# A change to a kernel

A Trainium2 kernel in Tile for eight cores. Each change is traced through the code before it is run; then its result is given, and at the end why.

## The inputs

From the reference program:

~~~python
D_MODEL = 1024
BATCH = 1
SEQ = 512
DEPTH = 1
GRID_W = 64
CTX_LEN = 256
RET_HEADS = 4
RET_QK = 128
RET_V = 256
RET_CHUNK = 128
RET_ROPE_BASE = 10000.0
MLA_HEADS = 8
MLA_NOPE = 64
MLA_ROPE = 32
MLA_V = 64
MLA_Q_RANK = 384
MLA_KV_RANK = 256
ROPE_BASE = 10000.0
Q_BLOCK = 128
D_FF = -(-8 * D_MODEL // (3 * 256)) * 256
IN_SPLITS = (RET_HEADS * RET_QK, RET_HEADS * RET_QK, RET_HEADS * RET_V, RET_HEADS * RET_V,
             MLA_Q_RANK, MLA_KV_RANK, MLA_ROPE, D_MODEL, D_MODEL)
IN_WIDTH = sum(IN_SPLITS)
LN_EPS = 1e-5
RMS_EPS = 1e-6
kernel_name = 'hybrid_retention_mla_prefix_dit_block'
_drawn_inputs = setup_float32
def setup_float32(seed: int = 0) -> dict:
    key = jax.random.key(0)
    ks = jax.random.split(key, 22)
    f32 = jnp.float32
    beta = (8.0 * DEPTH) ** -0.25
    def nrm(k, shape, scale):
        return jax.random.normal(k, shape, f32) * scale
    dec0 = jnp.log(jnp.exp2(5.0 + jnp.arange(RET_HEADS, dtype=f32)) - 1.0)
    return {
        'x': nrm(ks[0], (BATCH, SEQ, D_MODEL), 1.0),
        'c': nrm(ks[1], (BATCH, D_MODEL), 1.0),
        'ctx': nrm(ks[2], (BATCH, CTX_LEN, D_MODEL), 1.0),
        'c_ctx': nrm(ks[3], (D_MODEL,), 1.0),
        'w_ada': nrm(ks[4], (DEPTH, D_MODEL, 6 * D_MODEL), D_MODEL ** -0.5),
        'b_ada': nrm(ks[5], (DEPTH, 6 * D_MODEL), 0.02),
        'w_in': nrm(ks[6], (DEPTH, D_MODEL, IN_WIDTH), D_MODEL ** -0.5),
        'ret_decay_f': dec0 + nrm(ks[7], (DEPTH, RET_HEADS), 0.1),
        'ret_decay_b': dec0 + nrm(ks[8], (DEPTH, RET_HEADS), 0.1),
        'w_ret_o': nrm(ks[9], (DEPTH, RET_HEADS * RET_V, D_MODEL), beta * (RET_HEADS * RET_V) ** -0.5),
        'mla_q_norm': 1.0 + nrm(ks[10], (DEPTH, MLA_Q_RANK), 0.02),
        'w_uq': nrm(ks[11], (DEPTH, MLA_Q_RANK, MLA_HEADS * (MLA_NOPE + MLA_ROPE)), MLA_Q_RANK ** -0.5),
        'mla_kv_norm': 1.0 + nrm(ks[12], (DEPTH, MLA_KV_RANK), 0.02),
        'w_ukv': nrm(ks[13], (DEPTH, MLA_KV_RANK, MLA_HEADS * (MLA_NOPE + MLA_V)), MLA_KV_RANK ** -0.5),
        'w_mla_o': nrm(ks[14], (DEPTH, MLA_HEADS * MLA_V, D_MODEL), beta * (MLA_HEADS * MLA_V) ** -0.5),
        'w_out': nrm(ks[15], (DEPTH, D_MODEL, D_MODEL), beta * D_MODEL ** -0.5),
        'ln1_g': 1.0 + nrm(ks[16], (DEPTH, D_MODEL), 0.02),
        'ln1_b': nrm(ks[17], (DEPTH, D_MODEL), 0.02),
        'w_gu': nrm(ks[18], (DEPTH, D_MODEL, 2 * D_FF), D_MODEL ** -0.5),
        'w_down': nrm(ks[19], (DEPTH, D_FF, D_MODEL), beta * D_FF ** -0.5),
        'ln2_g': 1.0 + nrm(ks[20], (DEPTH, D_MODEL), 0.02),
        'ln2_b': nrm(ks[21], (DEPTH, D_MODEL), 0.02),
    }
def setup_float32(seed=0):
    import zlib
    import numpy as np
    out = dict(_drawn_inputs(seed))
    spreads = {}
    factors = {'ctx': 3.847,
     'b_ada': 3.48,
     'mla_q_norm': 8.0,
     'w_uq': 4.912,
     'mla_kv_norm': 8.0,
     'ln1_g': 2.773,
     'ln1_b': 2.757,
     'ln2_g': 2.942,
     'ln2_b': 2.748}
    for name, (base, spread) in spreads.items():
        noise = np.random.default_rng([zlib.crc32(name.encode()), seed]).standard_normal(out[name].shape)
        drawn = base * np.exp(spread * noise) if base else spread * noise
        out[name] = __import__('jax').numpy.asarray(drawn.astype(out[name].dtype))
    for name, factor in factors.items():
        out[name] = (out[name] * factor).astype(out[name].dtype)
    return out
def setup_inputs():
    return {k: jnp.asarray(v).astype(jnp.bfloat16) for k, v in setup_float32(0).items()}
~~~

## The kernel

This version passes the check below. Parts that the changes do not touch are left out, as marked.

~~~python
import numpy as np
import ml_dtypes
from concourse import mybir
import concourse.bass as bass
from concourse.kernels.custom_comms.operand import DstId, remote_transfer
from concourse.libnrt import PhysicalAddress, get_dma_mask_from_physical, logical_to_physical_core_id
BF = mybir.dt.bfloat16
F32 = mybir.dt.float32
HF = mybir.dt.float16
ACT = mybir.ActivationFunctionType
ALU = mybir.AluOpType
AX = mybir.AxisListType
C8 = ("core_a", "core_b", "hbm")
G8 = [list(range(8))]
ds = bass.ds
ALPHA = 2.0 ** 0.25
def input_shard_spec():
    return {"w_ada": (None, C8, None), "c": (None, C8), "c_ctx": (C8,)}
def _tables():
    bf = ml_dtypes.bfloat16
    t = {}
    t["ident"] = np.eye(128, dtype=np.float32).astype(bf)
# ... lines 23 to 58 left out
        cc = 128 * u + j
# ... lines 60 to 96 left out
def kernel(tc, ins, outs):
    nc = tc.nc
    T = {k: nc.inline_tensor(v, name="tb_" + k) for k, v in _tables().items()}
    V, S, PE, GP, SY = nc.vector, nc.scalar, nc.tensor, nc.gpsimd, nc.sync
    with tc.sbuf_pool(name="sb", bufs=1) as sb, tc.psum_pool(name="ps", bufs=8) as pp:
        tags = {"w1": "A", "pT": "B", "wdn": "A", "wdq": "B", "bc": "B", "wg": "C", "mf": "C", "kvc": "D", "sil": "D",
                "va": "E", "acts": "E", "xs": "F", "fd": "F", "dexp": "G", "ubd": "G", "wro": "Q", "o2": "Q", "dtm": "J", "ax": "J", "il": "H", "q1": "H", "rel": "I",
                "q2": "I", "rtab": "L", "axa": "L", "hc": "M", "xa": "M",
                "esq": "N", "tq": "N", "wuq": "O", "tt": "O", "wada": "P", "late": "P"}
        def T_(name, shape, dt=BF):
            return sb.tile(list(shape), dt, name=name, tag=tags.get(name, name))
        def PS(shape=(128, 512), dt=F32):
            return pp.tile(list(shape), dt, name="ps", tag="ps")
        def load(dst, src, gate=None, eng=SY):
            i = eng.dma_start(out=dst, in_=src)
            if gate is not None:
                tc.add_manual_dep(i.ins, gate.ins.name,
                                  mybir.DependencyInfo(mybir.DependencyClass.Sync, mybir.DependencyReason.DATA), reason="pace")
            return i
        dum = T_("dum", (128, 2), F32)
        V.memset(dum[:], 0.0)
        S.activation(out=dum[:], in_=dum[:], func=ACT.Silu)
# ... lines 119 to 122 left out
        load(ident[:], T["ident"][:, :])
        wada = T_("wada", (128, 6144))
        for i in range(2):
            load(wada[:, i * 1024:(i + 1) * 1024], ins["w_ada"][0, :, i * 1024:(i + 1) * 1024])
        ones = T_("ones", (128, 512))
        V.memset(ones[:], 1.0)
# ... lines 129 to 131 left out
        ada1r = T_("ada1r", (128, 8, 32), F32)
        ada2r = T_("ada2r", (128, 8, 32), F32)
        strx = T_("strx", (128, 2, 256))
        e2r = T_("e2r", (128, 8, 480), HF)
        retr = T_("retr", (128, 4, 512))
        mlr = T_("mlr", (128, 4, 256))
        zrv = T_("zrv", (128, 4, 512))
        tar = T_("tar", (128, 4, 512))
# ... lines 140 to 142 left out
        fin = T_("fin", (128, 2, 8, 256))
        recv = [ada1r, ada2r, strx, e2r, retr, mlr, zrv, tar, trr, str_, fr, fin]
        names = ["A1", "E2", "ST", "RT", "A2", "ML", "Z", "T", "TO", "F0", "F1", "N0", "N1", "E2L", "TOL"]
        ET = mybir.EngineType
        with tc.collective(replica_groups=G8, shared_outs=[r[:] for r in recv], sems=len(names)) as cc, \
                tc.manual_schedule(engines={ET.PE, ET.DVE, ET.Activation, ET.Pool}):
            sem = {n: cc.sems[i] for i, n in enumerate(names)}
            def bcast(name, dst, src):
                inc = cc.remote_dma_broadcast_einops(dst, src, remote_sem=sem[name], repeat="R p f -> S p R f")
                cc.wait_inc(sem[name], inc, acquire=[dst])
            def link(base, node, a, b):
                pa, pb = (logical_to_physical_core_id(base + r, node, trn_type="TRN2") for r in (a, b))
                return get_dma_mask_from_physical(pa, pb), pb
            def send(name, items, acquire, only=None, local=None):
                plans = {me: items(me) for me in range(8)}
                def count(base, node, me):
                    return sum(bin(link(base, node, s, me)[0]).count("1") for s in range(8) for it in plans[s] if it[0] == me)
                total = 0
                for arm in tc.SwitchCoreId([ET.Pool], n=512):
# ... lines 162 to 168 left out
                    if local is not None:
                        n_l = sum(bin(link(base, arm.node_id_4, me, r)[0]).count("1") for r, _, _ in plans[me])
                        cc.wait_inc(sem[name + "L"], n_l, acquire_for_writing=local, block_collective=True)
                    total = count(base, arm.node_id_4, me)
                    if only is not None and me == only:
# ... lines 174 to 176 left out
            def send_quad(*parts):
                for arm in tc.SwitchCoreId([ET.Pool], n=512):
                    me = arm.logical % 8
                    base = arm.logical - me
                    for name, items, _ in parts:
                        plan = items(me)
                        per = 16 // len(plan)
                        trs = []
                        for i, (r, dst, src) in enumerate(plan):
                            m, pd = link(base, arm.node_id_4, me, r)
                            mine = ((1 << per) - 1) << (i * per)
                            assert m & mine == mine
                            pa = PhysicalAddress.from_phys(pd, node_id=arm.node_id_4)
                            trs.append(remote_transfer(dst_ids=[DstId(rid=pa.rid, pnc=pa.pnc)], dma_engine_mask=mine, remote_sem=sem[name].sem, src=src, dst=dst))
                        cc.remote_dma_fused(trs)
                for name, _, acquire in parts:
                    cc.wait_inc(sem[name], 16, acquire=acquire)
            def quad(me):
                return [me - me % 4 + (me % 4 + i) % 4 for i in range(4)]
            decr = T_("decr", (128, 2))
            load(decr[:, 0:1], ins["ret_decay_f"][:, ds(g, 1)].partition_broadcast(128).rearrange("q a b -> q (a b)"), eng=S)
            load(decr[:, 1:2], ins["ret_decay_b"][:, ds(g, 1)].partition_broadcast(128).rearrange("q a b -> q (a b)"), eng=S)
            xs = T_("xs", (128, 2, 1024))
            load(xs[:], ins["x"][0].rearrange("(h t p) d -> p h t d", h=2, p=128)[:, ds(u, 1), :, :].rearrange("p a t d -> p (a t) d"))
            cs_ = T_("cs", (128, 1024))
            load(cs_[:], ins["ctx"][0][ds(u * 128, 128), :])
            vrow = T_("vrow", (69, 128))
            load(vrow[0:48, :], ins["b_ada"][0].rearrange("(k p) -> k p", p=128), eng=GP)
# ... lines 205 to 208 left out
            pc = T_("pc", (128, 76), F32)
            load(pc[:], T["pc"][:, :, :][ds(pid, 1), :, :].rearrange("a p f -> (a p) f"), eng=GP)
            half = T_("half", (128, 2), F32)
            GP.memset(half[:], -0.5)
            eps = T_("eps", (128, 1), F32)
            GP.memset(eps[:], 1e-5)
            def warm(n):
                w_ = PS()
                for _ in range(n):
                    PE.matmul(w_[:], lhsT=ones[:, 0:128], rhs=ones[:], start=True, stop=True)
            warm(6)
            p0 = PS((128, 2), BF)
            PE.transpose(p0[:], crow[:], ident[0:2, 0:2])
            sc = T_("sc", (128, 2), HF)
            S.activation(out=sc[:], in_=p0[:], func=ACT.Silu)
            warm(3)
            pa = PS((128, 16, 2))
            for j in range(16):
                PE.matmul(pa[:, j, :], lhsT=wada[:, j * 128:(j + 1) * 128], rhs=sc[:], start=True, stop=True)
            ada1 = T_("ada1", (128, 32), F32)
            gA1 = V.tensor_copy(out=ada1[:], in_=pa[:].rearrange("p j c -> p (j c)"))
            bcast("A1", ada1r[:], ada1[:])
            dec = T_("dec", (128, 2), F32)
            V.tensor_copy(out=dec[:], in_=decr[:])
# ... lines 233 to 239 left out
            rel = T_("rel", (128, 2, 256), F32)
            GP.iota(rel[:], pattern=[[-128, 2], [1, 256]], base=0, channel_multiplier=-1, allow_small_or_imprecise_dtypes=True)
            il = T_("il", (128, 2, 256), F32)
            GP.iota(il[:, 0, :], pattern=[[1, 256]], base=1, channel_multiplier=0, allow_small_or_imprecise_dtypes=True)
            GP.iota(il[:, 1, :], pattern=[[-1, 256]], base=256, channel_multiplier=0, allow_small_or_imprecise_dtypes=True)
            identh = T_("identh", (128, 128), HF)
            GP.tensor_copy(out=identh[:], in_=ident[:])
# ... lines 247 to 256 left out
            w1 = T_("w1", (128, 8, 768))
            load(w1[:, :, 128:256], w_in[:, :, ds(g * 128 + 512, 128)], gA1)
            load(w1[:, :, 0:128], w_in[:, :, ds(g * 128, 128)], gA1)
            rtab = T_("rtab", (128, 2, 512))
            load(rtab[:], T["rtab"][:, :, :, :][ds(u, 1), :, :, :].rearrange("a p c f -> (a p) c f"), gA1)
            perm = T_("perm", (128, 128))
            load(perm[:], T["perm"][:, :], gA1)
            load(w1[:, :, 256:512], w_in[:, :, ds(g * 256 + 1024, 256)], gA1)
            wuq = T_("wuq", (128, 3, 2, 128))
            wuqv = ins["w_uq"][0].rearrange("(c p) f -> p c f", p=128)
            for hh in range(2):
                load(wuq[:, :, hh, 0:96], wuqv[:, :, ds(g * 192 + hh * 96, 96)], gA1)
            wkv = T_("wkv", (128, 2, 2, 2, 64))
            load(wkv[:].rearrange("p c h a e -> p c (h a e)"), ins["w_ukv"][0].rearrange("(c p) f -> p c f", p=128)[:, :, ds(g * 256, 256)], gA1)
            qtab = T_("qtab", (128, 256), F32)
            load(qtab[64:128, :], T["qtab"][:, :, :][ds(u, 1), :, :].rearrange("a p f -> (a p) f"), gA1)
            px_ = []
            for kk in range(2):
# ... lines 275 to 290 left out
            mod = T_("mod", (128, 16, 2), F32)
            V.tensor_reduce(out=mod[:].rearrange("p j c -> p (j c)"), in_=ada1r[:].rearrange("p r f -> p f r"), axis=AX.X, op=ALU.add)
            V.tensor_tensor(out=mod[:], in0=mod[:], in1=vcol[:, 0:16].unsqueeze(2).broadcast_to([128, 16, 2]), op=ALU.add)
            V.tensor_scalar(out=mod[:, 8:16, :], in0=mod[:, 8:16, :], scalar1=1.0, scalar2=None, op0=ALU.add)
            hT = T_("hT", (128, 8, 256), HF)
            hc = T_("hc", (128, 8, 128), HF)
            hE = T_("hE", (128, 8, 96), HF)
            def modulate(dst, src, k, c):
                if k < 4:
                    V.tensor_scalar(out=dst, in0=src, scalar1=mod[:, 8 + k, c:c + 1], scalar2=mod[:, k, c:c + 1], op0=ALU.mult, op1=ALU.add)
                else:
                    S.activation(out=dst, in_=src, func=ACT.Identity, scale=mod[:, 8 + k, c:c + 1], bias=mod[:, k, c:c + 1])
            for k in (0, 4, 1, 5, 2, 6, 3, 7):
                modulate(hE[:, k, 0:64], px_[k // 4][:, k % 4, ds(g * 64, 64)], k, 0)
                modulate(hE[:, k, 64:96], pct[k // 4][:, k % 4, ds(g * 32, 32)], k, 1)
            for k in (0, 4, 1, 5, 2, 6, 3, 7):
                modulate(hT[:, k, :], px_[k // 4][:, k % 4, :], k, 0)
# ... lines 308 to 328 left out
            S.activation(out=esq[:, 0:384], in_=pe1[:], func=ACT.Square, accum_out=ess[:, 0:1])
            V.tensor_scalar(out=ess[:, 0:1], in0=ess[:, 0:1], scalar1=1.0 / 384, scalar2=1e-6, op0=ALU.mult, op1=ALU.add)
            S.activation(out=esq[:, 384:640], in_=pe2[:, 0:256], func=ACT.Square, accum_out=ess[:, 1:2])
            S.activation(out=dum[:], in_=dum[:], func=ACT.Exp)
            nd = T_("nd", (96, 672), HF)
            k1 = T_("k1", (96, 32), F32)
            k2 = T_("k2", (96, 32), F32)
            V.tensor_scalar(out=ess[:, 1:2], in0=ess[:, 1:2], scalar1=1.0 / 256, scalar2=1e-6, op0=ALU.mult, op1=ALU.add)
            GP.tensor_tensor(out=ess[:], in0=ess[:], in1=half[0:96, 0:2], op=ALU.pow)
            V.tensor_tensor(out=k1[:], in0=pe2[:, 256:288], in1=pc[0:96, 12:44], op=ALU.mult)
# ... lines 339 to 341 left out
            for s_ in range(2):
                V.tensor_tensor(out=k2v[:, :, s_, :], in0=ev[:, :, 1 - s_, :], in1=kv_[:, :, s_, :], op=ALU.mult)
            V.tensor_tensor(out=nd[:, 640:672], in0=k1[:], in1=k2[:], op=ALU.add)
            V.tensor_scalar(out=nd[:, 0:384], in0=pe1[:], scalar1=ess[:, 0:1], scalar2=None, op0=ALU.mult)
            S.activation(out=nd[:, 384:640], in_=pe2[:, 0:256], func=ACT.Identity, scale=ess[:, 1:2])
# ... lines 347 to 359 left out
            def e2items(me):
                out = []
                for r in [(me + i) % 8 for i in range(8)]:
                    same = r // 4 == me // 4
                    n = 480 if same else 288
                    out.append((r, e2r[:, me % 4 + (0 if same else 4), 0:n], e2s[:, 0:n]))
                return out
# ... lines 367 to 376 left out
            gK = V.tensor_tensor(out=kq1[:], in0=pqk[:].rearrange("p a b -> p (a b)"), in1=rtab[:, 0, :], op=ALU.mult)
            load(w1[:, :, 512:768], w_in[:, :, ds(g * 256 + 2048, 256)], gK)
            wg = T_("wg", (128, 8, 512))
            load(wg[:, :, 0:256], w_in[:, :, ds(g * 256 + 3744, 256)], gK)
            load(wg[:, :, 256:512], w_in[:, :, ds(g * 256 + 4768, 256)], gK)
            um = T_("um", (24, 14), F32)
            load(um[:], T["um"][:, :], gK)
            xq = T_("xq", (128, 2, 256))
            load(xq[:], ins["x"][0].rearrange("(h t p) d -> p h t d", h=2, p=128)[:, ds(u, 1), :, ds(g * 256, 256)].rearrange("p a t d -> p (a t) d"), gK)
            load(wada[:, 2048:4096], ins["w_ada"][0, :, 2048:4096], gK)
            pqk2 = PS()
            PE.matmul(pqk2[:], lhsT=perm[:], rhs=kb[:], start=True, stop=True)
            V.tensor_tensor(out=kq2[:], in0=pqk2[:], in1=rtab[:, 1, :], op=ALU.mult)
            kq = T_("kq", (128, 2, 256))
            V.tensor_tensor(out=kq[:].rearrange("p a b -> p (a b)"), in0=kq1[:], in1=kq2[:], op=ALU.add)
            for k in (0, 4, 1, 5, 2, 6, 3, 7):
                modulate(hc[:, k, :], pct[k // 4][:, k % 4, :], k, 1)
# ... lines 394 to 405 left out
            def vmm(t):
                for k in range(8):
                    PE.matmul(pvv[:, t, :], lhsT=hT[:, k, t * 128:(t + 1) * 128], rhs=w1[:, k, 256:512], start=k == 0, stop=k == 7)
# ... lines 409 to 420 left out
            for j in range(2):
                PE.matmul(pat_[:, j, :], lhsT=kq[:, 0, j * 128:(j + 1) * 128], rhs=kq[:, 1, :], start=True, stop=True)
            at = T_("at", (128, 2, 256))
            V.tensor_tensor(out=at[:].rearrange("p j i -> p (j i)"), in0=pat_[:].rearrange("p j i -> p (j i)"), in1=dm[:, 0:512], op=ALU.mult)
# ... lines 425 to 448 left out
            def kT_evac(hh):
                for nn in range(2):
                    S.copy(out=kTa[0:64, hh, nn * 384:(nn + 1) * 384], in_=pk[nn][64 * hh:64 * hh + 64, :])
                S.copy(out=kTa[64:96, hh, :].rearrange("p (r t) -> p r t", r=8), in_=e2r[64:96, :, 192:288])
            for hh in range(2):
                S.mul(out=qa[0:64, hh, :], in_=pq[hh][0:64, :], mul=96.0 ** -0.5)
            for hh in range(2):
                V.tensor_tensor(out=q1[64:96, hh, :], in0=pq[hh][64:96, :], in1=qtab[64:96, :], op=ALU.mult)
                V.tensor_tensor(out=q2[64:96, hh, :], in0=pq[hh][96:128, :], in1=qtab[96:128, :], op=ALU.mult)
                V.tensor_tensor(out=qa[64:96, hh, :], in0=q1[64:96, hh, :], in1=q2[64:96, hh, :], op=ALU.add)
            kT_evac(0)
            psp = PS((128, 2, 256))
            pso = PS((128, 2, 256))
            sts = T_("sts", (128, 2, 256))
            for d in range(2):
                for t in range(2):
                    PE.matmul(psp[:, d, :], lhsT=kd[:, 4 * d + 2 + t, :], rhs=vb[:, t, :], start=t == 0, stop=False)
                PE.matmul(psp[:, d, :], lhsT=kd[:, 4 * d + 1, :], rhs=vc[:], start=False, stop=True)
            gST = S.copy(out=sts[:], in_=psp[:])
            kT_evac(1)
            for d in range(2):
                PE.matmul(pso[:, d, :], lhsT=kd[:, 4 * d, :], rhs=vc[:], start=True, stop=True)
            send("ST", lambda me: [((me + 4) % 8, strx[:], sts[:])], [strx[:]])
            GP.tensor_tensor(out=qd[:], in0=kq[:, 1:2, :].broadcast_to([128, 2, 256]), in1=dm[:, 512:1024].rearrange("p (a b) -> p a b", a=2), op=ALU.mult)
            load(wada[:, 4096:6144], ins["w_ada"][0, :, 4096:6144], gST)
            wro = T_("wro", (128, 8, 256))
            load(wro[:], ins["w_ret_o"][0].rearrange("(k p) c -> p k c", p=128)[:, :, ds(g * 256, 256)], gST)
            wmo = T_("wmo", (128, 4, 256))
            load(wmo[:], ins["w_mla_o"][0].rearrange("(k p) c -> p k c", p=128)[:, :, ds(g * 256, 256)], gST)
            S.copy(out=sto[:], in_=pso[:])
            kvc = T_("kvc", (128, 2, 768), HF)
            for c in range(2):
                GP.tensor_copy(out=kvc[:, c, :].rearrange("p (r t) -> p r t", r=8), in_=e2r[:, :, c * 96:c * 96 + 96])
            gt = T_("gt", (128, 4, 256))
            pgs = {}
            def gate_mm(i, n0, n1):
                if i not in pgs:
                    pgs[i] = PS((128, 2, 256))
                for n in range(n0, n1):
                    dc, k = n // 8, n % 8
                    PE.matmul(pgs[i][:, dc, :], lhsT=wg[:, k, (i * 2 + dc) * 128:(i * 2 + dc + 1) * 128], rhs=hT[:, k, :], start=k == 0, stop=k == 7)
                if n1 == 16:
                    S.activation(out=gt[:, i * 2:i * 2 + 2, :], in_=pgs[i][:], func=ACT.Tanh, scale=0.5)
            mx = T_("mx", (128, 4, 2), F32)
            nm = T_("nm", (128, 4), F32)
            pT = T_("pT", (128, 2, 6, 256))
            gQ, gP = [], []
            def s_max(hh):
                for qt in range(2):
                    for nn in range(2):
                        psc = PS((128, 384))
                        PE.matmul(psc[:], lhsT=qa[0:96, hh, qt * 128:(qt + 1) * 128], rhs=kTa[0:96, hh, nn * 384:(nn + 1) * 384], start=True, stop=True)
                        V.tensor_reduce(out=mx[:, hh * 2 + qt, nn:nn + 1], in_=psc[:], axis=AX.X, op=ALU.max)
                hs = slice(hh * 2, hh * 2 + 2)
                V.tensor_tensor(out=nm[:, hs], in0=mx[:, hs, 0], in1=mx[:, hs, 1], op=ALU.max)
                V.tensor_scalar(out=zt[:, hs, 96], in0=nm[:, hs], scalar1=-1.0 / 64, scalar2=None, op0=ALU.mult)
                V.scalar_tensor_tensor(out=zt[:, hs, 97], in0=nm[:, hs], scalar=-1.0 / 64, in1=zt[:, hs, 96], op0=ALU.mult, op1=ALU.subtract)
            def s_row(hh):
                pz = PS((128, 2, 128))
                for i in range(2):
                    PE.matmul(pz[:, i, :], lhsT=zt[:, hh * 2 + i, :], rhs=ident[:], start=True, stop=True)
                gQ.append(S.copy(out=qa[96:98, hh, :], in_=pz[96:98, :, :].rearrange("p i q -> p (i q)")))
            def s_exp(hh):
                for kk in range(3):
                    psc = PS((128, 2, 256))
                    for j in range(2):
                        kt = kk * 2 + j
                        PE.matmul(psc[:, j, :], lhsT=kTa[0:98, hh, kt * 128:(kt + 1) * 128], rhs=qa[0:98, hh, :], start=True, stop=True)
                    gP.append(S.activation(out=pT[:, hh, kk * 2:kk * 2 + 2, :], in_=psc[:], func=ACT.Exp))
            wout = T_("wout", (128, 8, 256))
            load(wout[:], ins["w_out"][0].rearrange("(k p) c -> p k c", p=128)[:, :, ds(g * 256, 256)], gST)
            wgu = T_("wgu", (128, 8, 2, 704))
            wguv = ins["w_gu"][0].rearrange("(k p) c -> p k c", p=128)
            def load_wgu(k, gate):
                for ab in range(2):
                    load(wgu[:, k:k + 2, ab, :], wguv[:, k:k + 2, ds(g * 704 + 2816 * ab, 704)], gate)
            load_wgu(0, gST)
            psg = [PS((128, 256)) for _ in range(2)]
            sgt = T_("sgt", (128, 2, 256))
            def sgate(t):
                for k in range(8):
                    PE.matmul(psg[t][:], lhsT=hT[:, k, t * 128:(t + 1) * 128], rhs=w1[:, k, 512:768], start=k == 0, stop=k == 7)
                S.activation(out=sgt[:, t, :], in_=psg[t][:], func=ACT.Tanh, scale=0.5)
            def sgate_mul(t):
                V.scalar_tensor_tensor(out=sg[:, t, :], in0=sgt[:, t, :], scalar=1.0, in1=psg[t][:], op0=ALU.add, op1=ALU.mult)
            load_wgu(2, gST)
            sgate(0)
            po = [PS((128, 256)) for _ in range(2)]
            s_max(0)
            sgate(1)
            s_max(1)
            s_row(0)
            for it in range(2):
                for jc in range(2):
                    PE.matmul(po[it][:], lhsT=at[:, jc, it * 128:(it + 1) * 128], rhs=vb[:, jc, :], start=jc == 0, stop=False)
            s_exp(0)
            bst = T_("bst", (128, 2, 6), F32)
            bag = T_("bag", (128, 2, 2), F32)
            for it in range(2):
                for d in range(2):
                    PE.matmul(po[it][:], lhsT=qd[:, d, it * 128:(it + 1) * 128], rhs=sto[:, d, :], start=False, stop=False)
                for d in range(2):
                    PE.matmul(po[it][:], lhsT=qd[:, d, it * 128:(it + 1) * 128], rhs=strx[:, d, :], start=False, stop=d == 1)
            s_row(1)
            for it in range(2):
                V.bn_stats(out=bst[:, it, :], in_=po[it][:])
                V.bn_aggr(out=bag[:, it, :], in_=bst[:, it, :])
            pvms = []
            for kk in range(2):
                pvm = PS((128, 3, 2, 64))
                for j in range(3):
                    kt = kk * 3 + j
                    for c in range(2):
                        PE.matmul(pvm[:, j].rearrange("p h e -> p (h e)"), lhsT=kvc[:, c, kt * 128:(kt + 1) * 128], rhs=wkh[:, c, 1].rearrange("p h e -> p (h e)"), start=c == 0, stop=c == 1)
                pvms.append(pvm)
            s_exp(1)
            rs = T_("rs", (128, 2), F32)
            V.tensor_scalar(out=rs[:], in0=bag[:, :, 1], scalar1=4.0, scalar2=4e-5, op0=ALU.mult, op1=ALU.add)
            GP.tensor_tensor(out=rs[:], in0=rs[:], in1=half[:, 0:2], op=ALU.pow)
            for kk in range(2):
                S.copy(out=va[:, kk * 3:kk * 3 + 3, :, 0:64], in_=pvms[kk][:])
            ro = T_("ro", (128, 2, 256))
            rr = T_("rr", (128, 2, 256))
            sgate_mul(0)
            sgate_mul(1)
            for it in range(2):
                V.tensor_scalar(out=ro[:, it, :], in0=po[it][:], scalar1=bag[:, it, 0:1], scalar2=rs[:, it:it + 1], op0=ALU.subtract, op1=ALU.mult)
                V.tensor_tensor(out=rr[:, it, :], in0=ro[:, it, :], in1=sg[:, it, :], op=ALU.mult)
            S.activation(out=dum[:], in_=lg[:, 0:2], func=ACT.Silu)
            pm = PS((128, 4, 65))
            def pm_mm(hh):
                for qt in range(2):
                    for kt in range(6):
                        PE.matmul(pm[:, qt * 2 + hh, :], lhsT=pT[:, hh, kt, qt * 128:(qt + 1) * 128], rhs=va[:, kt, hh, :], start=kt == 0, stop=kt == 5)
            ptr = PS((128, 2, 256), BF)
            for it in range(2):
                for vv in range(2):
                    PE.transpose(ptr[:, vv, it * 128:(it + 1) * 128], rr[:, it, vv * 128:(vv + 1) * 128], ident[:])
            rets = T_("rets", (128, 512))
            gRT = V.tensor_copy(out=rets[:], in_=ptr[:].rearrange("p a b -> p (a b)"))
            pm_mm(0)
            pm_mm(1)
            gate_mm(0, 0, 4)
            rc = T_("rc", (128, 4), F32)
            V.reciprocal(out=rc[:], in_=pm[:, :, 64])
            om = T_("om", (128, 4, 64))
            V.tensor_tensor(out=om[:], in0=pm[:, :, 0:64], in1=rc[:].unsqueeze(2).broadcast_to([128, 4, 64]), op=ALU.mult)
            pmt = PS((128, 256), BF)
            for qt in range(2):
                PE.transpose(pmt[:, qt * 128:(qt + 1) * 128], om[:, qt * 2:qt * 2 + 2, :].rearrange("p h e -> p (h e)"), ident[:])
            mls = T_("mls", (128, 256))
            gML = V.tensor_copy(out=mls[:], in_=pmt[:])
            send_quad(("RT", lambda me: [(r, retr[:, me % 4, :], rets[:]) for r in quad(me)], [retr[:]]),
                      ("ML", lambda me: [(r, mlr[:, me % 4, :], mls[:]) for r in quad(me)], [mlr[:]]))
            pa2 = PS((128, 32))
            for j in range(32):
                PE.matmul(pa2[:, j:j + 1], lhsT=wada[:, 2048 + j * 128:2048 + (j + 1) * 128], rhs=sc[:, 0:1], start=True, stop=True)
            ada2 = T_("ada2", (128, 32), F32)
            gA2 = V.tensor_copy(out=ada2[:], in_=pa2[:])
            bcast("A2", ada2r[:], ada2[:])
            pace = T_("pace", (128, 2), F32)
            gY = GP.memset(pace[:, 1:2], 0.0)
            load_wgu(4, gY)
            load_wgu(6, gY)
            gate_mm(0, 4, 16)
            gate_mm(1, 0, 8)
            pzr = [PS((128, 256)) for _ in range(2)]
            zr = T_("zr", (128, 2, 256))
            for dc in range(2):
                if dc:
                    gate_mm(1, 8, 16)
                for k in range(8):
                    PE.matmul(pzr[dc][:], lhsT=wro[:, k, dc * 128:(dc + 1) * 128], rhs=retr[:, k // 2, (k % 2) * 256:(k % 2) * 256 + 256], start=k == 0, stop=k == 7)
                V.scalar_tensor_tensor(out=zr[:, dc, :], in0=gt[:, dc, :], scalar=1.0, in1=pzr[dc][:], op0=ALU.add, op1=ALU.mult)
            pzm = [PS((128, 256)) for _ in range(2)]
            zm = T_("zm", (128, 2, 256))
            zz = T_("zz", (128, 512))
            for dc in range(2):
                for k in range(4):
                    PE.matmul(pzm[dc][:], lhsT=wmo[:, k, dc * 128:(dc + 1) * 128], rhs=mlr[:, k, :], start=k == 0, stop=k == 3)
                V.scalar_tensor_tensor(out=zm[:, dc, :], in0=gt[:, 2 + dc, :], scalar=1.0, in1=pzm[dc][:], op0=ALU.add, op1=ALU.mult)
                gZ = V.tensor_tensor(out=zz[:, dc * 256:(dc + 1) * 256], in0=zr[:, dc, :], in1=zm[:, dc, :], op=ALU.add)
            m2 = T_("m2", (128, 32), F32)
            V.tensor_reduce(out=m2[:], in_=ada2r[:].rearrange("p r f -> p f r"), axis=AX.X, op=ALU.add)
            V.tensor_tensor(out=m2[:], in0=m2[:], in1=vcol[:, 16:48], op=ALU.add)
            own = T_("own", (128, 3, 2), F32)
            AB = T_("AB", (128, 2, 8), F32)
            V.scalar_tensor_tensor(out=AB[:, 0, :], in0=m2[:, 16:24], scalar=1.0, in1=vcol[:, 48:56], op0=ALU.add, op1=ALU.mult)
            V.tensor_scalar(out=own[:, 0, :], in0=m2[:, ds(g * 2, 2)], scalar1=0.5, scalar2=None, op0=ALU.mult)
            V.tensor_copy(out=own[:, 1, :], in_=AB[:, 0, ds(g * 2, 2)])
            V.tensor_tensor(out=own[:, 2, :], in0=own[:, 0, :], in1=own[:, 1, :], op=ALU.mult)
            g2c = T_("g2c", (128, 8))
            V.tensor_copy(out=g2c[:], in_=m2[:, 24:32])
            V.scalar_tensor_tensor(out=AB[:, 1, :], in0=m2[:, 16:24], scalar=1.0, in1=vcol[:, 56:64], op0=ALU.add, op1=ALU.mult)
            V.tensor_tensor(out=AB[:, 1, :], in0=AB[:, 1, :], in1=m2[:, 8:16], op=ALU.add)
            ABb = T_("ABb", (128, 8, 2))
            V.tensor_copy(out=ABb[:].rearrange("p k a -> p a k"), in_=AB[:])
            send_quad(("Z", lambda me: [(r, zrv[:, me % 4, :], zz[:]) for r in quad(me)], [zrv[:]]))
            gX = GP.memset(pace[:, 0:1], 0.0)
            wdn = T_("wdn", (128, 6, 1024))
            for f0, f1 in ((0, 2), (2, 4), (4, 5)):
                load(wdn[:, f0:f1, :], ins["w_down"][0, ds(g * 704 + f0 * 128, (f1 - f0) * 128), :].rearrange("(c p) d -> p c d", p=128), gX)
            load(wdn[0:64, 5, :], ins["w_down"][0, ds(g * 704 + 640, 64), :], gX)
            pxq = PS((128, 2, 256), BF)
            for dc in range(2):
                for t in range(2):
                    PE.transpose(pxq[:, dc, t * 128:(t + 1) * 128], xq[:, t, dc * 128:(dc + 1) * 128], ident[:])
            ax = T_("ax", (128, 2, 256), F32)
            S.mul(out=ax[:], in_=pxq[:], mul=ALPHA)
            late = T_("late", (128, 4096))
            g2b = late[:, 0:1024]
            for kk in range(2):
                pg = PS()
                for k in range(4):
                    PE.matmul(pg[:, k * 128:(k + 1) * 128], lhsT=g2c[:, kk * 4 + k:kk * 4 + k + 1].broadcast_to([128, 128]), rhs=ident[:], start=True, stop=True)
                S.copy(out=g2b[:, kk * 512:(kk + 1) * 512], in_=pg[:])
            axa = T_("axa", (128, 2, 256), F32)
            for dc in range(2):
                V.tensor_scalar(out=axa[:, dc, :], in0=ax[:, dc, :], scalar1=own[:, 1, dc:dc + 1], scalar2=None, op0=ALU.mult)
            wf5 = T_("wf5", (128, 8, 128))
            for ab in range(2):
                S.copy(out=wf5[:, :, 64 * ab:64 * ab + 64], in_=wgu[:, :, ab, 640:704])
            pu = PS((128, 12, 2))
            def col_sums(f0, f1):
                for f in range(f0, f1):
                    for ab in range(2 if f < 5 else 1):
                        for k in range(8):
                            PE.matmul(pu[:, f * 2 + ab, :], lhsT=wgu[:, k, ab, f * 128:f * 128 + 128] if f < 5 else wf5[:, k, :], rhs=ABb[:, k, :], start=k == 0, stop=k == 7)
            for f in range(5):
                warm(1 + f // 2)
                col_sums(f, f + 1)
            warm(2)
            py = [PS((128, 256)) for _ in range(2)]
            ta = T_("ta", (128, 512))
            for dc in range(2):
                for k in range(8):
                    PE.matmul(py[dc][:], lhsT=wout[:, k, dc * 128:(dc + 1) * 128], rhs=zrv[:, k // 2, (k % 2) * 256:(k % 2) * 256 + 256], start=k == 0, stop=k == 7)
                gT = V.scalar_tensor_tensor(out=ta[:, dc * 256:(dc + 1) * 256], in0=py[dc][:], scalar=own[:, 2, dc:dc + 1], in1=axa[:, dc, :], op0=ALU.mult, op1=ALU.add)
            tn = T_("tn", (128, 2, 256))
            for dc in range(2):
                V.scalar_tensor_tensor(out=tn[:, dc, :], in0=py[dc][:], scalar=own[:, 0, dc:dc + 1], in1=ax[:, dc, :], op0=ALU.mult, op1=ALU.add)
            tq = T_("tq", (128, 2, 256))
            S.activation(out=tq[:], in_=tn[:], func=ACT.Square)
            tt = T_("tt", (128, 4, 2, 2, 32))
            for dc in range(2):
                S.copy(out=tt[:, :, dc, :, :].rearrange("q g t p -> q g (t p)"), in_=tn[:, dc, :].rearrange("q (g f) -> q g f", g=4))
            warm(6)
            pss = PS((128, 2, 2))
            for t in range(2):
                for i, src in enumerate((tn, tq)):
                    for dc in range(2):
                        PE.matmul(pss[:, t, i:i + 1], lhsT=src[:, dc, t * 128:(t + 1) * 128], rhs=ones[:, 0:1], start=dc == 0, stop=dc == 1)
            sth = T_("sth", (128, 4), F32)
            gTO = V.tensor_copy(out=sth[:], in_=pss[:].rearrange("p t i -> p (t i)"))
            send_quad(("T", lambda me: [(r, tar[:, me % 4, :], ta[:]) for r in quad(me)], [tar[:]]),
                      ("TO", lambda me: [(r, str_[:, me % 4, :], sth[:]) for r in quad(me)]
                 + [(r, trr[:, me % 4, :], tt[:, r % 4].rearrange("q c t p -> q (c t p)")) for r in quad(me)], [str_[:], trr[:]]))
            bc = T_("bc", (128, 3072))
            for i, nme in enumerate(("ln1_g", "ln1_b")):
                load(bc[0:64, i * 1024:(i + 1) * 1024], ins[nme][0:1, :].partition_broadcast(64).rearrange("q a d -> q (a d)"), gTO)
            for j, nme in enumerate(("ln2_g", "ln2_b")):
                for i in range(4):
                    load(bc[32 * i:32 * i + 32, 2048 + 256 * j:2304 + 256 * j], ins[nme][0:1, 256 * i:256 * i + 256].partition_broadcast(32).rearrange("q a d -> q (a d)"), gTO)
# ... lines 712 to 721 left out
            def ffn1(f):
                if f == 5:
                    pf[5] = PS((128, 256))
                    for k in range(8):
                        PE.matmul(pf[5][:], lhsT=wf5[:, k, :], rhs=tar[:, k // 2, (k % 2) * 256:(k % 2) * 256 + 256], start=k == 0, stop=False)
                    return
                pf[f] = PS((128, 2, 256))
                for ab in range(2):
                    for k in range(8):
                        PE.matmul(pf[f][:, ab, :], lhsT=wgu[:, k, ab, f * 128:f * 128 + 128], rhs=tar[:, k // 2, (k % 2) * 256:(k % 2) * 256 + 256], start=(k == 0 and ab == 0), stop=False)
            st4 = T_("st4", (128, 2, 2), F32)
            mn = T_("mn", (128, 2), F32)
# ... lines 734 to 742 left out
            V.tensor_tensor(out=ubd[:], in0=put[:].unsqueeze(1).broadcast_to([24, 12, 128]), in1=um[:, 0:12].unsqueeze(2).broadcast_to([24, 12, 128]), op=ALU.mult)
            V.tensor_reduce(out=st4[:].rearrange("p t i -> p (t i)"), in_=str_[:].rearrange("p r f -> p f r"), axis=AX.X, op=ALU.add)
            V.tensor_scalar(out=mn[:], in0=st4[:, :, 0], scalar1=-1.0 / 1024, scalar2=None, op0=ALU.mult)
            V.tensor_scalar(out=va_[:], in0=st4[:, :, 1], scalar1=1.0 / 1024, scalar2=1e-5, op0=ALU.mult, op1=ALU.add)
            V.tensor_tensor(out=sd[:], in0=mn[:], in1=mn[:], op=ALU.mult)
            V.tensor_tensor(out=va_[:], in0=va_[:], in1=sd[:], op=ALU.subtract)
# ... lines 749 to 757 left out
            for t in range(2):
                PE.matmul(pmr[:, t * 128:(t + 1) * 128], lhsT=mrl[:, t].rearrange("p j a -> p (j a)"), rhs=ident[:], start=True, stop=True)
                for x_ in range(2):
                    PE.matmul(prs[:, t * 128:(t + 1) * 128], lhsT=rhl[:, x_, t:t + 1].broadcast_to([128, 128]), rhs=ident[:], start=x_ == 0, stop=x_ == 1)
# ... lines 762 to 768 left out
            def ffn1_close(f):
                m = 128 if f < 5 else 64
                if f == 5:
                    PE.matmul(pf[5][:], lhsT=ubd[:, 10, :], rhs=mr[:], start=False, stop=True)
                    for ab in range(2):
                        V.tensor_tensor(out=mf[0:64, 5, ab, :], in0=pf[5][64 * ab:64 * ab + 64], in1=rstd[64 * ab:64 * ab + 64], op=ALU.mult)
                else:
                    for ab in range(2):
                        PE.matmul(pf[f][:, ab, :], lhsT=ubd[:, f * 2 + ab, :], rhs=mr[:], start=False, stop=ab == 1)
                    V.tensor_tensor(out=mf[:, f], in0=pf[f][:], in1=rstd[:].unsqueeze(1).broadcast_to([128, 2, 256]), op=ALU.mult)
                S.activation(out=sil[0:m, f, :], in_=mf[0:m, f, 0, :], func=ACT.Silu)
            def ffn1_act(f):
                m = 128 if f < 5 else 64
                V.tensor_tensor(out=acts[0:m, f, :].rearrange("p (t m q) -> p m t q", t=2, m=4), in0=sil[0:m, f, :].rearrange("p (m t q) -> p m t q", t=2, m=4),
                                in1=mf[0:m, f, 1, :].rearrange("p (m t q) -> p m t q", t=2, m=4), op=ALU.mult)
# ... lines 784 to 790 left out
            def ffn2_mm(t, f0, f1):
                for dh in (1, 0):
                    if f0 == 0:
                        pd[t][dh] = PS()
                    for f in range(f0, f1):
                        m = 128 if f < 5 else 64
                        PE.matmul(pd[t][dh][:], lhsT=acts[0:m, f, t * 128:(t + 1) * 128], rhs=wdn[0:m, f, dh * 512:(dh + 1) * 512], start=f == 0, stop=f == 5)
            def ffn2(t):
                S.copy(out=fd[:, t, 512:1024], in_=pd[t][1][:])
                V.tensor_tensor(out=fd[:, t, 0:512], in0=pd[t][0][:], in1=g2b[:, 0:512], op=ALU.mult)
                send_quad(("F%d" % t, lambda me: [(r, fr[32 * (me % 4):32 * (me % 4) + 32, t, :], fd[32 * (r % 4):32 * (r % 4) + 32, t, :]) for r in quad(me)], [fr[:, t, :]]))
            pr = [None, None]
            pst = [None, None]
            def ln2x(t):
                pr[t] = PS((128, 256))
                for i in range(4):
                    PE.matmul(pr[t][:], lhsT=gx[:, 4 * t + i, :], rhs=xa[:, i * 256:i * 256 + 256], start=i == 0, stop=False)
            def ln2a(t):
                for i in range(4):
                    PE.matmul(pr[t][:], lhsT=gsel[:, i, :], rhs=fr[:, t, i * 256:i * 256 + 256], start=False, stop=i == 3)
                V.bn_stats(out=f2[:, t, :], in_=pr[t][:])
                V.bn_aggr(out=a2[:, t, 0:2], in_=f2[:, t])
                V.scalar_tensor_tensor(out=a2[:, t, 1:2], in0=a2[:, t, 0:1], scalar=a2[:, t, 0:1], in1=a2[:, t, 1:2], op0=ALU.mult, op1=ALU.add)
                pst[t] = PS((128, 2))
                PE.matmul(pst[t][:], lhsT=g4[:], rhs=a2[:, t, 0:2], start=True, stop=True)
            def ln2b(t):
                V.tensor_copy(out=a2[:, t, 2:4], in_=pst[t][:])
                V.scalar_tensor_tensor(out=r2[:, t, 0:1], in0=a2[:, t, 2:3], scalar=a2[:, t, 2:3], in1=a2[:, t, 3:4], op0=ALU.mult, op1=ALU.subtract)
                S.activation(out=r2[:, t, 1:2], in_=r2[:, t, 0:1], func=ACT.Sqrt, scale=-1.0, bias=eps[:])
                V.scalar_tensor_tensor(out=o1[:, t, :], in0=pr[t][:], scalar=a2[:, t, 2:3], in1=bc[:, 2048:2304], op0=ALU.subtract, op1=ALU.mult)
            def ln2c(t):
                V.reciprocal(out=r2[:, t, 0:1], in_=r2[:, t, 1:2])
                V.scalar_tensor_tensor(out=o2[:, t, :], in0=o1[:, t, :], scalar=r2[:, t, 0:1], in1=bc[:, 2304:2560], op0=ALU.mult, op1=ALU.add)
                send("N%d" % t, lambda me: [(0, fin[:, t, me, :], o2[:, t, :])], [fin[:, t]], only=0)
            def scale_wdn(f):
                m = 128 if f < 5 else 64
                GP.tensor_tensor(out=wdn[0:m, f, 512:1024], in0=wdn[0:m, f, 512:1024], in1=g2b[0:m, 512:1024], op=ALU.mult)
# ... lines 828 to 842 left out
            V.bn_aggr(out=fag[:], in_=fst[:])
            V.tensor_scalar(out=frs[:], in0=fag[:, 1:2], scalar1=1e-5, scalar2=None, op0=ALU.add)
            GP.tensor_tensor(out=frs[:], in0=frs[:], in1=half[0:64, 0:1], op=ALU.pow)
            for f in range(3, 6):
# ... lines 847 to 862 left out
            V.tensor_tensor(out=xn, in0=xn, in1=bc[0:64, 0:1024], op=ALU.mult)
            V.tensor_tensor(out=xa[:], in0=xn, in1=bc[0:64, 1024:2048], op=ALU.add)
            ffn2_mm(0, 0, 4)
            ffn2_mm(1, 0, 2)
# ... lines 867 to 884 left out
~~~

## The check

Each version is built for the chip and then run in the instruction-level simulator with its race detector on. The run must end, and the outputs must be finite and agree with the reference within bounds. A version can fail by a data race, a semaphore race, a deadlock, NaN or inf, wrong values, a read of memory that it has not written, or a refusal by the build. The simulator fills memory that was never written with NaN and refuses most reads of bytes that still belong to an earlier tile. Tile gives a tile its slot at its first write; tiles of one tag take their slots in the order in which the code first writes them, while other ready work may be reordered; a deadlock over slots is found when the kernel is built.

## Change 1, to the kernel above

~~~diff
--- before.py
+++ after.py
@@ -531,7 +531,7 @@
                 S.activation(out=sgt[:, t, :], in_=psg[t][:], func=ACT.Tanh, scale=0.5)
             def sgate_mul(t):
                 V.scalar_tensor_tensor(out=sg[:, t, :], in0=sgt[:, t, :], scalar=1.0, in1=psg[t][:], op0=ALU.add, op1=ALU.mult)
-            load_wgu(2, gST)
+            load(wgu[:, 2:4, 0, :], wguv[:, 2:4, ds(g * 704, 704)], gST)
             sgate(0)
             po = [PS((128, 256)) for _ in range(2)]
             s_max(0)
@@ -562,6 +562,10 @@
                         PE.matmul(pvm[:, j].rearrange("p h e -> p (h e)"), lhsT=kvc[:, c, kt * 128:(kt + 1) * 128], rhs=wkh[:, c, 1].rearrange("p h e -> p (h e)"), start=c == 0, stop=c == 1)
                 pvms.append(pvm)
             s_exp(1)
+            pa2 = PS((128, 32))
+            for j in range(32):
+                PE.matmul(pa2[:, j:j + 1], lhsT=wada[:, 2048 + j * 128:2048 + (j + 1) * 128], rhs=sc[:, 0:1], start=True, stop=True)
+            gate_mm(0, 0, 4)
             rs = T_("rs", (128, 2), F32)
             V.tensor_scalar(out=rs[:], in0=bag[:, :, 1], scalar1=4.0, scalar2=4e-5, op0=ALU.mult, op1=ALU.add)
             GP.tensor_tensor(out=rs[:], in0=rs[:], in1=half[:, 0:2], op=ALU.pow)
@@ -574,6 +578,12 @@
             for it in range(2):
                 V.tensor_scalar(out=ro[:, it, :], in0=po[it][:], scalar1=bag[:, it, 0:1], scalar2=rs[:, it:it + 1], op0=ALU.subtract, op1=ALU.mult)
                 V.tensor_tensor(out=rr[:, it, :], in0=ro[:, it, :], in1=sg[:, it, :], op=ALU.mult)
+                if it == 0:
+                    ada2 = T_("ada2", (128, 32), F32)
+                    gA2 = V.tensor_copy(out=ada2[:], in_=pa2[:])
+                    bcast("A2", ada2r[:], ada2[:])
+                    gA2 = V.tensor_copy(out=ada2[:], in_=pa2[:])
+                    bcast("A2", ada2r[:], ada2[:])
             S.activation(out=dum[:], in_=lg[:, 0:2], func=ACT.Silu)
             pm = PS((128, 4, 65))
             def pm_mm(hh):
@@ -582,13 +592,15 @@
                         PE.matmul(pm[:, qt * 2 + hh, :], lhsT=pT[:, hh, kt, qt * 128:(qt + 1) * 128], rhs=va[:, kt, hh, :], start=kt == 0, stop=kt == 5)
             ptr = PS((128, 2, 256), BF)
             for it in range(2):
+                gate_mm(0, 4 + 2 * it, 6 + 2 * it)
                 for vv in range(2):
                     PE.transpose(ptr[:, vv, it * 128:(it + 1) * 128], rr[:, it, vv * 128:(vv + 1) * 128], ident[:])
             rets = T_("rets", (128, 512))
             gRT = V.tensor_copy(out=rets[:], in_=ptr[:].rearrange("p a b -> p (a b)"))
+            load(wgu[:, 2:4, 1, :], wguv[:, 2:4, ds(g * 704 + 2816, 704)], gRT)
             pm_mm(0)
             pm_mm(1)
-            gate_mm(0, 0, 4)
+            gate_mm(0, 8, 15)
             rc = T_("rc", (128, 4), F32)
             V.reciprocal(out=rc[:], in_=pm[:, :, 64])
             om = T_("om", (128, 4, 64))
@@ -600,34 +612,12 @@
             gML = V.tensor_copy(out=mls[:], in_=pmt[:])
             send_quad(("RT", lambda me: [(r, retr[:, me % 4, :], rets[:]) for r in quad(me)], [retr[:]]),
                       ("ML", lambda me: [(r, mlr[:, me % 4, :], mls[:]) for r in quad(me)], [mlr[:]]))
-            pa2 = PS((128, 32))
-            for j in range(32):
-                PE.matmul(pa2[:, j:j + 1], lhsT=wada[:, 2048 + j * 128:2048 + (j + 1) * 128], rhs=sc[:, 0:1], start=True, stop=True)
-            ada2 = T_("ada2", (128, 32), F32)
-            gA2 = V.tensor_copy(out=ada2[:], in_=pa2[:])
-            bcast("A2", ada2r[:], ada2[:])
             pace = T_("pace", (128, 2), F32)
             gY = GP.memset(pace[:, 1:2], 0.0)
             load_wgu(4, gY)
             load_wgu(6, gY)
-            gate_mm(0, 4, 16)
-            gate_mm(1, 0, 8)
-            pzr = [PS((128, 256)) for _ in range(2)]
-            zr = T_("zr", (128, 2, 256))
-            for dc in range(2):
-                if dc:
-                    gate_mm(1, 8, 16)
-                for k in range(8):
-                    PE.matmul(pzr[dc][:], lhsT=wro[:, k, dc * 128:(dc + 1) * 128], rhs=retr[:, k // 2, (k % 2) * 256:(k % 2) * 256 + 256], start=k == 0, stop=k == 7)
-                V.scalar_tensor_tensor(out=zr[:, dc, :], in0=gt[:, dc, :], scalar=1.0, in1=pzr[dc][:], op0=ALU.add, op1=ALU.mult)
-            pzm = [PS((128, 256)) for _ in range(2)]
-            zm = T_("zm", (128, 2, 256))
-            zz = T_("zz", (128, 512))
-            for dc in range(2):
-                for k in range(4):
-                    PE.matmul(pzm[dc][:], lhsT=wmo[:, k, dc * 128:(dc + 1) * 128], rhs=mlr[:, k, :], start=k == 0, stop=k == 3)
-                V.scalar_tensor_tensor(out=zm[:, dc, :], in0=gt[:, 2 + dc, :], scalar=1.0, in1=pzm[dc][:], op0=ALU.add, op1=ALU.mult)
-                gZ = V.tensor_tensor(out=zz[:, dc * 256:(dc + 1) * 256], in0=zr[:, dc, :], in1=zm[:, dc, :], op=ALU.add)
+            gate_mm(0, 15, 16)
+            gate_mm(1, 0, 16)
             m2 = T_("m2", (128, 32), F32)
             V.tensor_reduce(out=m2[:], in_=ada2r[:].rearrange("p r f -> p f r"), axis=AX.X, op=ALU.add)
             V.tensor_tensor(out=m2[:], in0=m2[:], in1=vcol[:, 16:48], op=ALU.add)
@@ -643,6 +633,20 @@
             V.tensor_tensor(out=AB[:, 1, :], in0=AB[:, 1, :], in1=m2[:, 8:16], op=ALU.add)
             ABb = T_("ABb", (128, 8, 2))
             V.tensor_copy(out=ABb[:].rearrange("p k a -> p a k"), in_=AB[:])
+            pzr = [PS((128, 256)) for _ in range(2)]
+            zr = T_("zr", (128, 2, 256))
+            for dc in range(2):
+                for k in range(8):
+                    PE.matmul(pzr[dc][:], lhsT=wro[:, k, dc * 128:(dc + 1) * 128], rhs=retr[:, k // 2, (k % 2) * 256:(k % 2) * 256 + 256], start=k == 0, stop=k == 7)
+                V.scalar_tensor_tensor(out=zr[:, dc, :], in0=gt[:, dc, :], scalar=1.0, in1=pzr[dc][:], op0=ALU.add, op1=ALU.mult)
+            pzm = [PS((128, 256)) for _ in range(2)]
+            zm = T_("zm", (128, 2, 256))
+            zz = T_("zz", (128, 512))
+            for dc in range(2):
+                for k in range(4):
+                    PE.matmul(pzm[dc][:], lhsT=wmo[:, k, dc * 128:(dc + 1) * 128], rhs=mlr[:, k, :], start=k == 0, stop=k == 3)
+                V.scalar_tensor_tensor(out=zm[:, dc, :], in0=gt[:, 2 + dc, :], scalar=1.0, in1=pzm[dc][:], op0=ALU.add, op1=ALU.mult)
+                gZ = V.tensor_tensor(out=zz[:, dc * 256:(dc + 1) * 256], in0=zr[:, dc, :], in1=zm[:, dc, :], op=ALU.add)
             send_quad(("Z", lambda me: [(r, zrv[:, me % 4, :], zz[:]) for r in quad(me)], [zrv[:]]))
             gX = GP.memset(pace[:, 0:1], 0.0)
             wdn = T_("wdn", (128, 6, 1024))
~~~

### Trace

1. The diff, hunk by hunk.
 - `load_wgu(2, gST)` becomes the `ab=0` half only: `wgu[:, 2:4, 0, :]`.
 - After `s_exp(1)`: `pa2` (PSUM tag `ps`, 32 matmuls from `wada[:, 2048:6144]`) and `gate_mm(0, 0, 4)`, which opens `pgs[0]`.
 - In the `ro`/`rr` loop at `it == 0`: `ada2`, then `V.tensor_copy` plus `bcast("A2", ...)`, both written twice. This touches semaphore `A2`, `ada2` and `ada2r`.
 - In the transpose loop: `gate_mm(0, 4, 6)` and `gate_mm(0, 6, 8)`.
 - After `gRT`: the load of `wgu[:, 2:4, 1, :]`. `gate_mm(0, 0, 4)` becomes `gate_mm(0, 8, 15)`.
 - The old `pa2`/`ada2`/`bcast` block goes, as do the old gate calls. `gate_mm(0, 15, 16)` and `gate_mm(1, 0, 16)` stand instead.
 - `pzr`, `zr`, `pzm`, `zm`, `zz` move below `ABb`.

2. `wgu` halves. `load_wgu(k)` wrote `wgu[:, k:k+2, ab, :]` from `wguv[:, k:k+2, ds(g*704 + 2816*ab, 704)]`. The new first line has `ab=0` with offset `g*704`. The new second line has `ab=1` with offset `g*704 + 2816`. Shapes are (128, 2, 704) on both sides. The union is the old union. The first readers are the `wf5` copies and `col_sums`, both later in the code than the second load. The pace gate `gRT` is assigned on the line just before its use. This part closes.

3. `pa2` moved up. Are its inputs written? `wada[:, 2048:4096]` is loaded under `gK` and `wada[:, 4096:6144]` under `gST`. Both loads are printed before `s_exp(1)`, so Tile has a write to order the matmuls after. `sc` dates from the early `Silu` of `p0`. Neither `gK` nor `gST` depends on `pa2`. `late`, which shares tag `P` with `wada`, is first written much later, in the `g2b` copies. The PE may stall for the loads, but no cycle arises.

4. PSUM slots: `bufs=8`, and one bank is the padded unit. Around `pa2`, the live tiles are `psg[0..1]` (until `sgate_mul`), `po[0..1]` (until `ro`) and `pvms[0..1]` (until the `va` copies), which is 6. The three `psc` tiles of `s_exp(1)` rotate through the other 2, each freed by an `Exp` on the scalar engine. Then `pa2` makes 7 and `pgs[0]` makes 8.
 Does anything that frees a slot wait on a later PE instruction? `pa2` waits for an `Exp` to release a `psc`, and that `Exp` needs only `kTa`/`qa` matmuls already issued. `pgs[0]` waits likewise. The next new tile, `ptr`, is written after `gate_mm(0, 4, 6)`. By then the `va` copies have only `pvms` as PSUM input, and `sgate_mul` needs `psg`, complete in PE order, and `sgt`, which the scalar engine writes from it. No cycle appears.
 After that come `pm` and `pmt`. `ptr` is freed by `rets`, `po` by `ro`, and `pa2` by the `ada2` copies. These fit.

5. The split gate group. `gate_mm` uses `dc, k = n // 8, n % 8`. The calls are (0,4), (4,6), (6,8), (8,15), (15,16), so n covers 0..15 once, in order.
 First trip: n=0 has `dc=0`, `start=True`. Middle: n=8 has `dc=1`, `start=True`, after n=7 closed `dc=0`. Last: n=15 has `stop=True`, and `n1 == 16` fires the `Tanh`.
 Does the start at n=8 damage `dc=0`? The Trainium skill's PSUM page says that a `first_mm` clears the bits of the bank but not the data. The `dc=0` sum is already complete, so it stays. The transposes interleaved at n=4..7 write `ptr`, a different tile in a different bank. `gate_mm(1, 0, 16)` runs once and fires its own `Tanh` for `gt[:, 2:4]`. Both precede the moved `zr` and `zm`. This closes.

6. The moved `pzr`/`zz` block. Its inputs are `retr`, `mlr`, `gt`, `wro` and `wmo`, all acquired or written earlier. `zz` still precedes `send_quad(("Z", ...))`. On the vector engine, `m2` now stands before `zr` and waits for `ada2r`. That arrival depends on pool sends already issued in program order, so nothing waits on `zr`. `own`, `g2c` and `ABb` do not read `zz`. This closes.

7. The `it == 0` block. Its lines are:
 `gA2 = V.tensor_copy(out=ada2[:], in_=pa2[:])`
 `bcast("A2", ada2r[:], ada2[:])`
 and the same two again. `bcast` runs `inc = cc.remote_dma_broadcast_einops(dst, src, remote_sem=sem[name], ...)` and then `cc.wait_inc(sem[name], inc, acquire=[dst])`.
 So each core increments `A2` on every core twice, and each core waits twice, each time for one round of increments. In the base version each of these names has one round on one semaphore: `A1`, `A2`, `ST`, `RT`, `ML`, `Z`, `T`, `TO`, `F0`, `F1`, `N0`, `N1`.

8. Can the first wait be met by round-two increments? Let the senders to core Y be cores 0 to 7, each adding inc/8 per round. Y's first wait needs inc in all, that is, eight shares.
 Take X = 1 and Z = 7. X passes its own first wait once all eight shares have reached X, Z's share to X included. X then rewrites `ada2` and broadcasts again. Z's round-one write to Y is a separate destination, and its arrival at X proves nothing about its arrival at Y.
 So Y may hold seven round-one shares without Z's and one round-two share from X: 7 + 1 = 8. The first wait on Y passes without Z's data.
 The Trainium skill's DMA page gives the same arithmetic: two DMAs in flight on one semaphore can let the wait for the first pass on increments of the second.

9. Does anything order X's second send after Y's first wait? The lines between are a vector copy on X and a pool broadcast on X. No line carries an acknowledgement from Y back to X after Y's wait. `wait_inc` on X sees only increments made on X's own semaphore. The question stays open on the printed lines, so the race stands.

10. Does it harm data? Both rounds carry the same `pa2` values, and `m2` reads `ada2r` after the second wait. With all sixteen shares required by then, every slot has landed. Values would come out right, and no core starves, since total increments equal total waits. The rewrite of `ada2` must follow the first broadcast's read of it, which is a local tile dependency. The second remote write onto `ada2r` after Y's first acquire also lacks an order with Y, but Y touches those bytes only after the second wait. The harm therefore sits on the semaphore rather than in the values.

11. Weighing. The `wgu` split, the gate split, the PSUM slots and the moved `zz` block all close. The doubled `bcast("A2", ...)` leaves a wait that increments of two different rounds can meet. This holds structurally on every core, whatever the timing, and the race detector is on. A report on `ada2r` as a data race is the second possibility. The forecast is a failure by a semaphore race on `A2`.

Verdict before the run: it fails with a semaphore race (chance of passing: 5 in 100).

### Result

The version failed with a data race.

~~~text
concourse.bass_interp.WorkerRaceCondition: Worker process crashed during simulation: 1 (exit code 1), 2 (exit code 1), 3 (exit code 1), 4 (exit code 1), 5 (exit code 1), 6 (exit code 1), 7 (exit code 1), 8 (exit code 1)
Worker 1 raised bass_rust.RaceCondition: Multi-core race on ada2r_121: prior op issued by core 1, current op issued by core 1 (detected on core 0)
WRITE(ada2r_121) without proper synchronization with prior op WRITE(ada2r_121) that updates collective_4_88 to 8, but this WRITE only waited on collective_4_88 >= 0.
Prior Instruction I-5828 :  PL RemoteDMABroadcastHostgenTriggerAnt wait:S[DVE_88]>=87 out=[dt.float32@ada2r_121_set:[[256, 128], [1, 256]]] in=[dt.float32@ada2_5826_set:[[32, 128], [1, 32]]] contiguous_bytes=128 remote_sem=105 remote_sem_name=collective_4_88 local_sem_update=SyncUpdate(sync_type='semaphore', id=139, ant_name='DMAHOSTGEN3_88', update_mode='sem-add-imm', update_value=16, update_reg=None) src_stride_d=0 src_stride_i=262144 src_stride_j=0 dst_stride_s=128 dst_stride_i=262144 dst_stride_j=0 dim_i=128 dim_j=1 dst_shared=False cce=0 cce_dtype=0 replica_group_size=8 port_peer_only=Fal [cut]
Current Instruction I-5831 :  PL RemoteDMABroadcastHostgenTriggerAnt wait:S[DVE_88]>=88 out=[dt.float32@ada2r_121_set:[[256, 128], [1, 256]]] in=[dt.float32@ada2_5826_set:[[32, 128], [1, 32]]] contiguous_bytes=128 remote_sem=105 remote_sem_name=collective_4_88 local_sem_update=SyncUpdate(sync_type='semaphore', id=116, ant_name='DMAHOSTGEN0_88', update_mode='sem-add-imm', update_value=16, update_reg=None) src_stride_d=0 src_stride_i=262144 src_stride_j=0 dst_stride_s=128 dst_stride_i=262144 dst_stride_j=0 dim_i=128 dim_j=1 dst_shared=False cce=0 cce_dtype=0 replica_group_size=8 port_peer_only=F [cut]
Prior Instruction Traceback:
File "kernel.py", line 584, in kernel
bcast("A2", ada2r[:], ada2[:])
File "kernel.py", line 151, in bcast
inc = cc.remote_dma_broadcast_einops(dst, src, remote_sem=sem[name], repeat="R p f -> S p R f")
~~~

## Trying a fix

Steps 7 to 10 find the doubled broadcast. The prior I-5828 and current I-5831, both issued by core 1, write core 0's `ada2r` on collective_4, that is `A2`: the prior reaches 8, the current waited on 0. One copy and one broadcast must remain.

~~~diff
--- before.py
+++ after.py
@@ -583,6 +583,4 @@
                     gA2 = V.tensor_copy(out=ada2[:], in_=pa2[:])
                     bcast("A2", ada2r[:], ada2[:])
-                    gA2 = V.tensor_copy(out=ada2[:], in_=pa2[:])
-                    bcast("A2", ada2r[:], ada2[:])
             S.activation(out=dum[:], in_=lg[:, 0:2], func=ACT.Silu)
             pm = PS((128, 4, 65))
~~~

With one copy and one push, each core adds 2 to every receiver's `A2`, 16 in all, and `m2` waits for the whole count. No second write to `ada2r` remains. The early `pa2`, the split gate group and the moved `zz` block stay; by recount at most eight PSUM tiles live together around `pgs[0]`. A slot deadlock or an ordering fault that the race hid is the remaining, small risk. Chance of passing: 92 in 100.

The patched version passed the check.

The run confirms that the race goes with the second push (the patched version was not run on a chip). The patch cures the fault and gives up only a repeat of equal data. The PSUM recount was not tested alone.

## Why change 1 failed

Core 1's two pushes write the same bytes of core 0's `ada2r`, and nothing orders the second after the landing of the first; the message names exactly this pair of writes. The deciding rule is a settled fact of the tools: `cc.wait_inc` with `acquire=` alone sees only increments made on the core's own semaphore, so it does not make a sender wait for its first push to land on a peer. Before the change, one push per sender and region needed no such order.

Both rounds carry equal `pa2` values, and `m2` needs both rounds' counts. On a chip the values would be right by this reasoning (not run); only the checker objects.

The trace in hindsight. Step 10 came near with "The second remote write onto `ada2r` after Y's first acquire also lacks an order with Y", but it set that write against Y rather than against the first push, dismissed it because Y touches the bytes only after the second wait, and step 11 ranked it second. The order that mattered is between two pushes from the same core.

Steps 7 to 9 rest on "each core waits twice" and "X passes its own first wait", and look only at the semaphore. No read of `ada2r` stands between the two broadcasts. The reader, `m2`, needs both rounds. Step 9's sentence "No line carries an acknowledgement from Y back to X after Y's wait" is right that nothing comes back to X; the same lack leaves X's second push unordered after its first, and the step draws only a race on the wait from it. Step 10's conclusion that "The harm therefore sits on the semaphore" and step 11's forecast of a semaphore race miss the data race that the message reports.

The printed code showed two pushes to the same `ada2r[:]` with only the first `bcast`'s `cc.wait_inc` and a vector copy between. Step 10's remark that the values come out right stands, but does not clear the detector. The patched version has no second broadcast, so neither suspicion applies there.

To carry over. When a change issues a remote push to a destination a second time, check what makes the sender wait for the first push to land before the second; a `wait_inc` with `acquire=` alone orders local accesses of that buffer and sees only increments made on the core's own semaphore. Equal data in both pushes does not satisfy the detector.
